# A change to a kernel

A Trainium2 kernel in raw Bass. Each change is traced through the code before it is run; then its result is given, and at the end why.

## The inputs

From the reference program:

~~~python
D_MODEL = 1024
BATCH = 1
SEQ = 512
DEPTH = 1
D_MIX = D_MODEL
D_MLSTM = D_MIX // 2
D_POOL = D_MIX - D_MLSTM
N_MLSTM_HEADS = 4
HEAD_DIM = D_MLSTM // N_MLSTM_HEADS
POOL_WINDOWS = (2, 4, 8, 16)
N_POOL_GROUPS = len(POOL_WINDOWS)
POOL_GROUP_DIM = D_POOL // N_POOL_GROUPS
N_DIRS = 2
N_GATE_COLS = N_DIRS * 2 * N_MLSTM_HEADS
D_IN_PROJ = 4 * D_MLSTM + N_GATE_COLS + D_POOL
D_FF = 4 * D_MODEL
CHUNK = 128
EPS = 1e-6
SSD_EXPAND = 2
D_INNER = SSD_EXPAND * D_MODEL
SSD_HEAD_DIM = 64
SSD_HEADS = D_INNER // SSD_HEAD_DIM
SSD_GROUPS = 4
SSD_HEADS_PER_GROUP = SSD_HEADS // SSD_GROUPS
SSD_STATE = 128
SSD_CONV = 4
SSD_CHUNK = 128
SSD_CONV_DIM = D_INNER + 2 * SSD_GROUPS * SSD_STATE
MLA_HEADS = 16
MLA_Q_LORA = 256
MLA_KV_LORA = 128
MLA_NOPE = 64
MLA_ROPE = 32
MLA_QK_DIM = MLA_NOPE + MLA_ROPE
MLA_V_DIM = 64
MLA_WIDTH = MLA_HEADS * MLA_V_DIM
ROPE_THETA = 10000.0
ATTN_Q_BLOCK = 128
D_FF_2 = 2816
FFN_CONV = 3
NORM_EPS = 1e-6
OFF_Z = D_INNER
def setup_inputs(seed=0):
    out = dict(first_inputs(seed))
    for name, value in second_inputs(seed + 1).items():
        if name != "x":
            out[name + "_2"] = value
    return out
def setup_inputs(seed=0):
    import zlib
    import numpy as np
    out = dict(_drawn_inputs(seed))
    spreads = {}
    factors = {'b_igate': 8.0,
     'g_head': 4.433,
     'norm_mix_g_2': 3.298,
     'conv_ssd_b_2': 4.123,
     'ssd_norm_g_2': 19.63,
     'q_a_norm_g_2': 8.0,
     'kv_a_norm_g_2': 8.0,
     'q_norm_g_2': 8.0,
     'k_norm_g_2': 8.0,
     'gate_b_2': 8.0,
     'norm_ffn_g_2': 11.54,
     'conv_ffn_b_2': 12.9,
     'd_skip_2': 42.096}
    for name, (base, spread) in spreads.items():
        noise = np.random.default_rng([zlib.crc32(name.encode()), seed]).standard_normal(out[name].shape)
        drawn = base * np.exp(spread * noise) if base else spread * noise
        out[name] = __import__('jax').numpy.asarray(drawn.astype(out[name].dtype))
    for name, factor in factors.items():
        out[name] = (out[name] * factor).astype(out[name].dtype)
    return out
~~~

## The kernel

This version passes the check below. Parts that the changes do not touch are left out, as marked.

~~~python
import numpy as np
import concourse.bass as bass
import concourse.mybir as mybir
P = 128
S = 512
D = 1024
KT = D // P
TOK = S // P
EPS = 1e-6
H1, DH = 4, 128
G1 = 36
WINDOWS = (2, 4, 8, 16)
SSD_H, SSD_P, SSD_G, XS_T, BC_T, TAPS = 32, 64, 4, 16, 8, 4
QH, QK, NOPE, ROPE, VD = 16, 96, 64, 32, 64
HU = 8
UP_T, TAPS_F = 22, 3
PAD = 8
SLAB = 16 * P
PHASES = [("u", 2), ("q", 2), ("k", 2), ("v", 2), ("o", 2), ("out", 4), ("ff1a", 8), ("ff2a", 8), ("ff1b", 8),
          ("ff2b", 8), ("misc", 2), ("xbc", 12), ("z", 8), ("gates", 8), ("ssd", 8), ("uq", 2), ("ukv", 2),
          ("mla", 4), ("wo", 4), ("upa", 16), ("downa", 8), ("upb", 6), ("downb", 4)]
WIDE = ("ff2a", "ff2b", "ssd", "downa")
OWN_BANKS = ("uq", "ukv")
SLAB0, SLABS, FREED, N_SLABS, _freed, _freed_wide = {}, {}, {}, 0, 0, 2
# ... lines 25 to 29 left out
    elif _name not in OWN_BANKS:
        FREED[_name], _freed = _freed, _freed + 2 * _n
COLS, N_COLS = {}, 0
# ... lines 33 to 39 left out
def build(nc, x_d, slabs_d, ada_d, cols_d, gate_w_d, pool_w_d, consts_d, inv_d, rope_d, qkg_d, out_d):
    f32, f32r, bf16 = mybir.dt.float32, mybir.dt.float32r, mybir.dt.bfloat16
    ALU, ACT, AX = mybir.AluOpType, mybir.ActivationFunctionType, mybir.AxisListType
    base = (nc.sbuf_base + 31) // 32 * 32
    K = 1024
    def at(name, shape, dt, offset):
        return nc.alloc_sbuf_tensor_at(name, [P] + shape, dt, offset=base + offset)
# ... lines 47 to 51 left out
    h_hi, h_lo = h[:, 0:KT, :], h[:, KT:, :]
    A = 96 * K
    Z = A + 106 * K
# ... lines 55 to 62 left out
    small = at("small", [16], f32, Z + 4224)
    eps, c_act = small[:, 0:1], small[:, 8:16]
    mean = at("mean", [P], f32, Z + 4288)
    ones = at("ones", [P], f32, Z + 4800)
    kr_col = at("kr_col", [TOK, ROPE], f32, Z + 5312)
    sq = at("sq", [2, S], f32, A + 93 * K)
    rs = at("rs", [S], f32, A + 97 * K)
    t0 = at("t0", [S], f32, A + 99 * K)
    t1 = at("t1", [S], f32, A + 101 * K)
    ADA_AT = [0, 8, 16, 24, 32, 40, 53, 69] + [0, 8, 16, 24, 53, 16, 24, 53] + [0, 8, 16, 40] * 2
    ada_chunk = [at(f"ada_chunk_{n}", [2048], f32, A + k * K) for n, k in enumerate(ADA_AT)]
    ada_sum = [at(f"ada_sum_{n}", [2048], f32, A + k * K) for n, k in enumerate((61, 61, 32))]
    UW = S + 2 * PAD
# ... lines 76 to 101 left out
    xbc = at("xbc", [XS_T + BC_T, S], f32, A)
    qa = at("qa", [3, S], f32, A + 48 * K)
# ... lines 104 to 110 left out
    acum = at("acum", [S], f32, A + 103 * K)
    nac_col = at("nac_col", [TOK, SSD_H], f32, A + 105 * K)
    dt_col = at("dt_col", [TOK, SSD_H], f32, A + 105 * K + 512)
    rope = at("rope", [2, TOK, ROPE // 2], f32, A + 87 * K)
    qk_g = at("qk_g", [2, QK], f32, A + 104 * K)
    zt = at("zt", [S], f32, A + 54 * K)
    ys_hi = at("ys_hi", [XS_T, S], f32r, A + 56 * K)
    ys_lo = at("ys_lo", [XS_T, S], f32r, A)
    mix = at("mix", [8, S], f32, A + 32 * K)
    gm = at("gm", [8, S], f32, A + 88 * K)
    q2 = at("q2", [QH, S], f32, 64 * K)
    k2 = at("k2", [QH, S], f32, A)
    v2 = at("v2", [TOK, QH * VD], f32, A + 56 * K)
    qn_hi = at("qn_hi", [3, S], f32r, A + 72 * K)
    qn_lo = at("qn_lo", [3, S], f32r, A + 78 * K)
    tt_at = [at(f"tt_{k}", [HU, QK], f32, A + k * K) for k in (48, 51, 56, 72)]
    tsq = at("tsq", [HU, QK], f32, A + 84 * K)
# ... lines 128 to 131 left out
    mx = at("mx", [2, 3, TOK], f32, A + 87 * K + 768)
    att = at("att", [QH, S], f32r, 64 * K)
    ao = at("ao", [S], f32, A + 53 * K)
    mt = at("mt", [S], f32, A + 84 * K)
    mm_hi = at("mm_hi", [8, S], f32r, A)
    mm_lo = at("mm_lo", [8, S], f32r, A + 16 * K)
    sq_l = at("sq_l", [2, S], f32, A + 56 * K)
    rs_l = at("rs_l", [S], f32, A + 60 * K)
    t0_l = at("t0_l", [S], f32, A + 62 * K)
    t1_l = at("t1_l", [S], f32, A + 64 * K)
    fpad = at("fpad", [2, S + 4], f32, A + 64 * K)
    facc = at("facc", [2, S], f32, A + 70 * K)
    fgate = at("fgate", [S], f32, A + 74 * K)
    fa = at("fa", [S], f32, A + 76 * K)
    banks = [nc.alloc_psum_tensor(f"bank{n}", [P, S], f32) for n in range(8)]
    sems = {}
    def sem(name):
        if name not in sems:
            sems[name] = nc.alloc_semaphore(name)
        return sems[name]
    def col(name, n=0, first=0, rows=P):
        return cols[first:first + rows, bass.ds(COLS[name] + n, 1)]
    class Steps:
        def __init__(self, eng, name):
            self.eng, self.sem, self.n, self.turn, self.per = eng, sem(name), 0, 0, 0
        def __call__(self, ins):
            self.n += 1
            ins.then_inc(self.sem, 1)
            self.eng.wait_ge(self.sem, self.per * self.turn + self.n)
        def tell(self, ins, name, value):
            ins.then_inc(sem(name), 1)
            self.eng.wait_ge(sem(name), value)
        def loop(self, turn, per):
            self.turn, self.per, self.start = turn, per, self.n
        def end(self, turns):
            assert self.n - self.start == self.per, (self.n - self.start, self.per)
            self.n, self.turn, self.per = self.start + self.per * turns, 0, 0
    def spans(back):
        out, used = [], 0
        for j in range(TOK):
            lo, hi = (0, P * (j + 1)) if back else (P * j, S)
            out.append((j, lo, hi, used))
            used += hi - lo
        return out
    def paired(back):
        out, used = [], 0
        for j in (1, 0, 2, 3) if back else (0, 1, 3, 2):
            lo, hi = (0, P * (j + 1)) if back else (P * j, S)
            out.append((j, lo, hi, used))
            used += hi - lo
        return out
    def diagonals(a, back):
        first, wide = (P, a[:, 2 * P:]) if back else (7 * P, a[:, 0:8 * P])
        wide = wide.rearrange("p (r c) -> p r c", r=2)
        near = a[:, first:first + 2 * P].rearrange("p (r c) -> p r c", r=2)
        far = wide[:, :, 3 * P:] if back else wide[:, :, 0:P]
        return far, near
    pool_banks, head_banks = [banks[n] for n in (5, 6, 7, 5)], [banks[n] for n in (4, 7, 2, 3)]
    def tt(n):
        return tt_at[3 if n % 3 == 2 and n >= 8 else n % 3]
    def score_place(j):
        return ((1, 0), (2, 0), (3, 0), (3, 256))[j]
    block = nc.Block()
    with block:
        @block.sync
        def _(sp):
            sp.dma_start(cols[:], cols_d).then_inc(sem("cols_in"), 16)
# ... lines 199 to 214 left out
        def _(pool):
            def split(slot, nth):
                pool.tensor_tensor(w_hi[:, slot, :], raw[:, slot, :], ones[:, 0:1].to_broadcast([P, SLAB]),
                                   ALU.mult).then_inc(sem("w_head"), 1)
                pool.wait_ge(sem("w_head"), nth)
                pool.tensor_tensor(w_lo[:, slot, :], raw[:, slot, :], w_hi[:, slot, :].bitcast(f32),
                                   ALU.subtract).then_inc(sem("w_split"), 1)
# ... lines 222 to 232 left out
        def _(act):
            do = Steps(act, "act_step")
            n_sq, n_root = 0, 0
            def fn(out, in_, f, **kw):
                return act.activation(out, in_, f, **kw)
            def tile_ready(name, t):
                act.wait_ge(sem("tile_done"), 2 * SLAB0[name] + t + 1)
            def free(ins, name, t):
                do.tell(ins, "bank_free", FREED[name] + t + 1)
            def squares(tiles, buf):
                nonlocal n_sq
                for tile in tiles:
                    if n_sq >= 2:
                        act.wait_ge(sem("sq_used"), n_sq - 1)
                    n_sq += 1
                    do.tell(fn(buf[:, (n_sq - 1) % 2, :], tile, ACT.Square), "sq_ready", n_sq)
            def root(buf, totals=None):
                nonlocal n_root
                if totals is None:
                    act.wait_ge(sem("sq_used"), n_sq)
                else:
                    act.wait_ge(sem("total_used"), totals)
                if n_root:
                    act.wait_ge(sem("root_used"), n_root)
                n_root += 1
                do.tell(fn(buf[:], banks[7][:], ACT.Sqrt, bias=eps), "root_ready", n_root)
            def norm():
                squares([x[:, k, :] for k in range(KT)], sq)
                root(rs)
            def heads(stage, shift=None):
                for k in range(KT):
                    n = KT * (stage - 1) + k + 1
                    act.wait_ge(sem("h_scaled"), n)
                    src = (t0, t1)[k % 2]
                    if shift is None:
                        do.tell(fn(h_hi[:, k, :], src[:], ACT.Copy), "h_head", n)
                    else:
                        do.tell(fn(h_hi[:, k, :], src[:], ACT.Identity, bias=mod[:, shift + k:shift + k + 1]), "h_head", n)
            def ada_load(n):
                act.dma_start(ada_chunk[n][:], ada_d[n, :, :]).then_inc(sem(f"ada_in{n}"), 16)
# ... lines 273 to 365 left out
            def conv_in(i, t):
                act.wait_ge(sem("tile_done"), 4 * i + 2 * SLAB0["xbc"] + t + 1)
                if not isinstance(i, int) or 4 * i + t > 1:
                    act.wait_ge(sem("conv_done"), 4 * i + t - 1)
                do.tell(fn(cpad[:, t % 2, TAPS - 1:TAPS - 1 + S], banks[t % 2][:], ACT.Copy), "bank_free",
                        4 * i + FREED["xbc"] + t + 1)
            def conv_out(i, t):
                act.wait_ge(sem("conv_done"), 4 * i + t + 1)
                do.tell(fn(xbc[:, 4 * i + t, :], cacc[:, t % 2, :], ACT.Silu), "xbc_ready", 4 * i + t + 1)
# ... lines 375 to 387 left out
            do.tell(fn(kr_col[:], banks[6][:].rearrange("p (t g) -> p t g", t=TOK)[:, :, 64:64 + ROPE], ACT.Copy),
                    "dt_col_ready", 1)
            def half_tanh(pair):
                act.wait_ge(sem("tile_done"), 2 * SLAB0["z"] + pair + 1)
                if pair:
                    act.wait_ge(sem("z_used"), pair)
                do.tell(fn(zt[:], banks[0][:], ACT.Tanh, scale=0.5), "z_tanh", pair + 1)
            for hd in range(SSD_H):
                act.wait_ge(sem("diagonal_made"), hd + 1)
                e2 = p2[:, hd % 2, :]
                for j, lo, hi, used in paired(0):
                    if j < TOK - 1:
                        do(fn(e2[:, used + P:used + hi - lo], banks[4 + hd % 2][:, lo + P:hi], ACT.Exp, bias=nac_col[:, j, hd:hd + 1]))
                two, two_more = diagonals(e2, 0)
                do(fn(two, two, ACT.Exp))
                do.tell(fn(two_more, two_more, ACT.Exp), "e2_made", hd + 1)
                if hd % 2 == 0 and hd:
                    half_tanh(hd // 2 - 1)
            half_tanh(XS_T - 1)
            act.wait_ge(sem("z_used"), XS_T)
            for g in range(SSD_G):
                squares([xbc[:, 4 * g + k, :] for k in range(4)], sq)
                root(rs)
            act.wait_ge(sem("root_used"), 4 + SSD_G)
            for t in range(16):
                tile_ready("gates", t)
                free(fn(mix[:, t, :] if t < 8 else gm[:, t - 8, :], banks[t % 2][:], ACT.Sigmoid, bias=col("gate_b", t)),
                     "gates", t)
            act.wait_ge(sem("mix_made"), 8)
            act.dma_start(rope[:], rope_d).then_inc(sem("rope_in"), 16)
            act.dma_start(qk_g[:], qkg_d).then_inc(sem("rope_in"), 16)
            squares([qa[:, k, :] for k in range(2)], sq_l)
            root(rs_l)
            squares([qa[:, 2, :]], sq_l)
            root(rs_l)
            def unit_in(n):
                keys, c, tok = n // 8, n // 4 % 2, n % 4
                if n % 2:
                    act.wait_ge(sem("tile_done"), 2 * (SLAB0["uq"] + n // 4) + n % 4 // 2 + 1)
                else:
                    act.wait_ge(sem("unit_done"), n // 2 + 1)
                if n >= 3:
                    act.wait_ge(sem("heads_turned"), n - 2)
                for half in range(2):
                    bank = banks[2 * (n % 2) + half]
                    part = slice(4 * half, 4 * half + 4)
                    if keys:
                        src = bank[:].rearrange("p (h e) -> p h e", h=4)
                        do(fn(tt(n)[:, part, 0:NOPE], src[:, :, 0:NOPE], ACT.Copy))
                        h0 = VD * (8 * c + 4 * half)
                        do(fn(v2[:, tok, h0:h0 + 4 * VD].rearrange("p (h e) -> p h e", h=4), src[:, :, NOPE:], ACT.Copy))
                        do(fn(tt(n)[:, part, NOPE:QK],
                              kr_col[:, tok, :].unsqueeze(1).to_broadcast([P, 4, ROPE]), ACT.Copy))
                    else:
                        do(fn(tt(n)[:, part, :], bank[:, 0:4 * QK].rearrange("p (h e) -> p h e", h=4), ACT.Copy))
                do.tell(fn(tsq[:], tt(n)[:], ACT.Square), "unit_squared", n + 1)
            def unit_out(n):
                keys, c, tok = n // 8, n // 4 % 2, n % 4
                act.wait_ge(sem("heads_turned"), n + 1)
                for half in range(2):
                    h0 = 8 * c + 4 * half
                    ins = fn((k2 if keys else q2)[0:QK, h0:h0 + 4, P * tok:P * tok + P],
                             banks[4 + 2 * (n % 2) + half][0:QK, :].rearrange("p (h t) -> p h t", h=4), ACT.Copy)
                    if half:
                        do.tell(ins, "heads_ready", n + 1)
                    else:
                        do(ins)
            act.wait_ge(sem("qn_made"), 3)
            def unit_root(n):
                act.wait_ge(sem("unit_summed"), n + 1)
                do.tell(fn(stat[:, n % 2, 1, :], stat[:, n % 2, 0, :], ACT.Sqrt, scale=1.0 / QK, bias=eps), "unit_root", n + 1)
# ... lines 459 to 504 left out
        def _(dve):
            do = Steps(dve, "dve_step")
            n_root = 0
            def free(ins, name, t, which="bank_free"):
                do.tell(ins, which, FREED[name] + t + 1)
            def split(hi, lo, src):
                do(dve.tensor_copy(hi, src))
                return dve.tensor_tensor(lo, src, hi.bitcast(f32), ALU.subtract)
            def inverse_root(buf):
                nonlocal n_root
                n_root += 1
                dve.wait_ge(sem("root_ready"), n_root)
                do(dve.reciprocal(buf[:], buf[:]))
            def add_to_x(name, gate=None, wide=False, total=0, chunk=None):
                for m in range(KT):
                    if chunk is not None:
                        add_chunk(chunk + m)
                    s = SLAB0[name] + (m if wide else m // 2)
                    dve.wait_ge(sem("tile_done"), 2 * s + (2 if wide else m % 2 + 1))
                    bank = banks[(2 if wide else 0) + m % 2]
                    if gate is None:
                        ins = dve.tensor_tensor(x[:, m, :], bank[:], x[:, m, :], ALU.add)
                    else:
                        ins = dve.scalar_tensor_tensor(x[:, m, :], bank[:], mod[:, gate + m:gate + m + 1], x[:, m, :],
                                                       ALU.mult, ALU.add)
                    free(ins, name, m, "bank_free_wide" if wide else "bank_free")
                    if total:
                        square, acc = (sq[:, n, :] for n in range(2))
                        if m == 0:
                            do(dve.tensor_tensor(acc, x[:, m, :], x[:, m, :], ALU.mult))
                        else:
                            do(dve.tensor_tensor(square, x[:, m, :], x[:, m, :], ALU.mult))
                            ins = dve.tensor_tensor(acc, acc, square, ALU.add)
                            if m < KT - 1:
                                do(ins)
                            else:
                                do.tell(ins, "total_ready", total)
            def add_chunk(n):
                acc = ada_sum[n // KT][:]
                dve.wait_ge(sem(f"ada_in{n}"), 16)
                if n % KT == 0:
                    ins = dve.tensor_scalar(acc, ada_chunk[n][:], c_act[:, 0:1], None, ALU.mult)
                else:
                    ins = dve.scalar_tensor_tensor(acc, ada_chunk[n][:], c_act[:, n % KT:n % KT + 1], acc, ALU.mult, ALU.add)
                do.tell(ins, "ada_used", n + 1)
            def mod_third(third, mean_of):
                dve.wait_ge(sem("mod_done"), third + 1)
                part = slice(16 * third, 16 * third + 16)
                first = COLS["b_ada"] + 16 * third
                do(dve.scalar_tensor_tensor(mod[:, part], banks[4][:, 0:16], float(mean_of), cols[:, first:first + 16],
                                            ALU.mult, ALU.add))
            def mod_gain(first, scale, name):
                do(dve.scalar_tensor_tensor(gain[:, first:first + KT], mod[:, scale:scale + KT], 1.0,
                                            cols[:, COLS[name]:COLS[name] + KT], ALU.add, ALU.mult))
            def modulated(stage, scale, shift=None):
                inverse_root(rs)
                first = KT * (stage - 1)
                def scaled(k):
                    do.tell(dve.scalar_tensor_tensor((t0, t1)[k % 2][:], x[:, k, :], scale(k), rs[:], ALU.mult, ALU.mult),
                            "h_scaled", first + k + 1)
                scaled(0)
                for k in range(KT):
                    if k + 1 < KT:
                        scaled(k + 1)
                    dve.wait_ge(sem("h_head"), first + k + 1)
                    src, head = (t0, t1)[k % 2][:], h_hi[:, k, :].bitcast(f32)
                    if shift is None:
                        ins = dve.tensor_tensor(h_lo[:, k, :], src, head, ALU.subtract)
                    else:
                        ins = dve.scalar_tensor_tensor(h_lo[:, k, :], src, mod[:, shift + k:shift + k + 1], head,
                                                       ALU.add, ALU.subtract)
                    do.tell(ins, "h_ready", first + k + 1)
                do.tell(dve.tensor_copy(small[:, 2:3], small[:, 0:1]), "root_used", n_root)
# ... lines 578 to 610 left out
            def scan(out, data0, data1, first, op0, op1, initial):
                rows_ = slice(first, first + H1)
                turn = slice(None, None, -1) if first else slice(None)
                do(dve.tensor_tensor_scan(out[rows_, turn], data0[rows_, turn], data1[rows_, turn], initial, op0, op1))
# ... lines 615 to 645 left out
            def weighted(n):
                head, back = n // 2, n % 2
                place = p1[:, back, :]
                dve.wait_ge(sem("e1_made"), n + 1)
                dve.wait_ge(sem("s1_done"), head + 1)
                for j, lo, hi, used in paired(back):
                    part = place[:, used:used + hi - lo]
                    do(dve.scalar_tensor_tensor(part, part, 1.0, banks[j][:, lo:hi], ALU.min, ALU.mult))
                keep = (keep_low if back else keep_up).unsqueeze(1).to_broadcast([P, 2, P])
                two, two_more = diagonals(place, back)
                do(dve.tensor_tensor(two, two, keep, ALU.mult))
                do.tell(dve.tensor_tensor(two_more, two_more, keep, ALU.mult), "p1_made", n + 1)
            def normalised(n):
                head, back = n // 2, n % 2
                dve.wait_ge(sem("pv1_done"), n + 1)
                do(dve.scalar_tensor_tensor(den1[:], banks[6][:], -1.0, floor1[:, back, :], ALU.mult, ALU.max))
                do(dve.tensor_tensor(den1[:], den1[:], banks[6][:], ALU.max))
                do(dve.reciprocal(den1[:], den1[:]))
                do.tell(dve.tensor_tensor(t1[:] if back else hm[:, head, :], banks[5][:], den1[:], ALU.mult), "h1_made", n + 1)
                if back:
                    do.tell(dve.tensor_tensor(hm[:, head, :], hm[:, head, :], t1[:], ALU.add), "hm_made", head + 1)
# ... lines 667 to 702 left out
            do.tell(dve.tensor_copy(small[:, 2:3], small[:, 0:1]), "root_used", n_root)
# ... lines 704 to 721 left out
            with dve.Fori(0, SLABS["xbc"] // 2) as i:
                do.loop(i, 4 * (TAPS - 1))
                for t in range(4):
                    n = 4 * i + t
                    dve.wait_ge(sem("bank_free"), 4 * i + FREED["xbc"] + t + 1)
                    if t >= 2:
                        dve.wait_ge(sem("xbc_ready"), 4 * i + t - 1)
# ... lines 729 to 741 left out
            for n in range(TOK * 4):
# ... lines 743 to 745 left out
                do.tell(dve.tensor_tensor(xdt[:, tok, S * quad:S * quad + S].rearrange("p (h e) -> p h e", h=8),
                                          banks[n % 4][:].rearrange("p (h e) -> p h e", h=8), scale, ALU.mult),
                        "xdt_made", n + 1)
            def gated_pair(pair):
                y = xbc[:, pair, :]
                dve.wait_ge(sem("pv2_done"), 2 * pair + 2)
                do.tell(dve.scalar_tensor_tensor(y, y, col("d_skip", pair), banks[6 + pair % 2][:], ALU.mult, ALU.add),
                        "ys_made", pair + 1)
                dve.wait_ge(sem("z_tanh"), pair + 1)
                free(dve.scalar_tensor_tensor(zt[:], zt[:], 1.0, banks[0][:], ALU.add, ALU.mult), "z", pair)
                do.tell(dve.scalar_tensor_tensor(y, zt[:], 0.5, y, ALU.mult, ALU.mult), "z_used", pair + 1)
            def diagonal_exponents(hd):
                dve.wait_ge(sem("bc2_done"), hd + 1)
                if hd >= 2:
                    dve.wait_ge(sem("pv2_done"), hd - 1)
                for nth, (j, lo, hi, used) in enumerate(paired(0)):
                    ins = dve.tensor_scalar(p2[:, hd % 2, used:used + P], banks[4 + hd % 2][:, lo:lo + P], nac_col[:, j, hd:hd + 1],
                                            0.0, ALU.add, ALU.min)
                    if nth < TOK - 1:
                        do(ins)
                    else:
                        do.tell(ins, "diagonal_made", hd + 1)
            diagonal_exponents(0)
            for hd in range(SSD_H):
# ... lines 770 to 777 left out
                    do(dve.tensor_tensor(two, two, keep, ALU.mult))
                    do.tell(dve.tensor_tensor(two_more, two_more, keep, ALU.mult), "sm_made", g + 1)
                dve.wait_ge(sem("e2_made"), hd + 1)
                do.tell(dve.tensor_tensor(p2[:, hd % 2, :], p2[:, hd % 2, :], sm[:], ALU.mult), "p2_made", hd + 1)
                if hd % 2 == 0 and hd:
                    gated_pair(hd // 2 - 1)
                if hd + 1 < SSD_H:
                    diagonal_exponents(hd + 1)
            gated_pair(XS_T - 1)
            do.tell(dve.memset(mean[:], 1.0 / (4 * P)), "mean_set", 3)
            for g in range(SSD_G):
                inverse_root(rs)
                for k in range(4 * g, 4 * g + 4):
                    do(dve.scalar_tensor_tensor(t1[:], xbc[:, k, :], col("ssd_g", k), rs[:], ALU.mult, ALU.mult))
                    ins = split(ys_hi[:, k, :], ys_lo[:, k, :], t1[:])
                    if k % 4 < 3:
                        do(ins)
                    else:
                        do.tell(ins, "root_used", n_root)
            dve.wait_ge(sem("bank_free"), FREED["gates"] + 16)
            for m in range(8):
                dve.wait_ge(sem("tile_done"), 2 * (SLAB0["ssd"] + m) + 2)
                do.tell(dve.tensor_tensor(mix[:, m, :], mix[:, m, :], banks[2 + m % 2][:], ALU.mult), "bank_free_wide",
                        FREED["ssd"] + m + 1)
                do.tell(dve.tensor_copy(small[:, 2:3], small[:, 0:1]), "mix_made", m + 1)
            do.tell(dve.memset(mean[:], 1.0 / (2 * P)), "mean_set", 4)
            for first, n in ((0, 2), (2, 1)):
                inverse_root(rs_l)
                for k in range(first, first + n):
                    do(dve.scalar_tensor_tensor(t1_l[:], qa[:, k, :], col("qa_g", k), rs_l[:], ALU.mult, ALU.mult))
                    do.tell(split(qn_hi[:, k, :], qn_lo[:, k, :], t1_l[:]), "qn_made", k + 1)
                if first == 0:
                    do.tell(dve.memset(mean[:], 1.0 / P), "mean_set", 5)
                do.tell(dve.tensor_copy(small[:, 2:3], small[:, 0:1]), "root_used", n_root)
            dve.wait_ge(sem("rope_in"), 32)
            def unit_sums(n):
                dve.wait_ge(sem("unit_squared"), n + 1)
                do.tell(dve.tensor_reduce(stat[:, n % 2, 0, :], tsq[:], AX.X, ALU.add), "unit_summed", n + 1)
            unit_sums(0)
            for n in range(16):
# ... lines 818 to 831 left out
            def maxima(hd):
                for i, lo, hi, used in spans(1):
                    dve.wait_ge(sem("s3_done"), TOK * hd + i + 1)
                    top, bias = (mx[:, hd % 2, n, i:i + 1] for n in range(2))
                    do(dve.tensor_reduce(top, banks[i][:, 0:hi], AX.X, ALU.max))
                    do.tell(dve.tensor_scalar(bias, top, -QK ** -0.5, None, ALU.mult), "max_made", TOK * hd + i + 1)
            maxima(0)
            for step in range(QH + 2):
# ... lines 840 to 848 left out
                if step >= 2 and step % 2:
                    pair = step // 2 - 1
                    dve.wait_ge(sem("pv3_done"), 2 * pair + 2)
                    do(dve.tensor_copy(ao[:], banks[7][:]))
                    do.tell(split(att[:, 2 * pair, :], att[:, 2 * pair + 1, :], ao[:]), "att_made", pair + 1)
            for m in range(8):
                dve.wait_ge(sem("tile_done"), 2 * SLAB0["mla"] + m + 1)
                free(dve.tensor_tensor(mt[:], gm[:, m, :], banks[m % 2][:], ALU.mult), "mla", m)
                do(dve.tensor_tensor(mix[:, m, :], mix[:, m, :], mt[:], ALU.add))
                do.tell(split(mm_hi[:, m, :], mm_lo[:, m, :], mix[:, m, :]), "mm_made", m + 1)
            do.tell(dve.memset(mean[:], 1.0 / D), "mean_set", 6)
            add_to_x("wo", total=3)
            modulated(4, lambda k: col("g_ffn2", k))
            do.tell(dve.memset(fpad[:], 0.0), "fpad_zeroed", 1)
            for up, done in (("upa", 0), ("upb", 16)):
                with dve.Fori(0, SLABS[up] // 2) as i:
                    do.loop(i, 2 * (2 * TAPS_F - 1 + 2))
                    for slot in range(2):
# ... lines 867 to 893 left out
        def _(pe):
            n_sq = 0
            def three(out, w, a, start, stop):
                pe.matmul(out, w[0], a[0], start=start, stop=False)
                pe.matmul(out, w[0], a[1], start=False, stop=False)
                return pe.matmul(out, w[1], a[0], start=False, stop=stop)
            def weights(slot, tile, n=1):
                part = slice(P * tile, P * (tile + n))
                return w_hi[:, slot, part], w_lo[:, slot, part]
            def product(name, hi, lo, kt=KT, slots=(0, 1), stage=None):
                wide = name in WIDE
                bank0, which = (2, "bank_free_wide") if wide else (0, "bank_free")
                def turn(i, slots=slots):
                    for slot in slots:
                        pe.wait_ge(sem("w_split"), 2 * i + SLAB0[name] + slot + 1)
                        for m in range(1 if wide else 2):
                            t = slot if wide else 2 * slot + m
                            per = 2 if wide else 4
                            before = FREED[name] + t - 1
                            if not isinstance(i, int) or before > 0:
                                pe.wait_ge(sem(which), per * i + before)
                            for k in range(kt):
                                last = three(banks[bank0 + t % 2][:], weights(slot, (16 if wide else KT) * m + k),
                                             (hi[:, k, :], lo[:, k, :]), k == 0, k == kt - 1)
                            last.then_inc(sem("tile_done"), 2 if wide else 1)
                if stage is not None:
                    pe.wait_ge(sem("w_split"), SLAB0[name] + 1)
                    if FREED[name]:
                        pe.wait_ge(sem("bank_free"), FREED[name])
                    for k in range(KT):
                        pe.wait_ge(sem("h_ready"), KT * (stage - 1) + k + 1)
                        for m in range(2):
                            last = three(banks[m][:], weights(0, KT * m + k), (hi[:, k, :], lo[:, k, :]), k == 0, k == KT - 1)
                            if k == KT - 1:
                                last.then_inc(sem("tile_done"), 1)
                    turn(0, (1,))
                elif SLABS[name] == 2:
                    turn(0)
                if SLABS[name] > 2:
                    with pe.Fori(0 if stage is None else 1, SLABS[name] // 2) as i:
                        turn(i)
            def sum_squares(n, buf, bank=banks[7]):
                nonlocal n_sq
                for k in range(n):
                    pe.wait_ge(sem("sq_ready"), n_sq + 1)
                    pe.matmul(bank[:], mean[:], buf[:, n_sq % 2, :], start=k == 0, stop=k == n - 1)\
                      .then_inc(sem("sq_used"), 1)
                    n_sq += 1
            def total_square(n):
                pe.wait_ge(sem("total_ready"), n)
                pe.matmul(banks[7][:], mean[:], sq[:, 1, :], start=True, stop=True).then_inc(sem("total_used"), 1)
            def mod_sums(third):
                pe.wait_ge(sem("ada_used"), KT * (third + 1))
                for m in range(16):
                    last = pe.matmul(banks[4][:, m:m + 1], ada_sum[third][:, P * m:P * m + P], mean[:, 0:1], start=True, stop=True)
                last.then_inc(sem("mod_done"), 1)
            def row(n, count):
                return ident[0:count, n:n + 1].to_broadcast([count, P])
# ... lines 952 to 966 left out
            for c in range(2):
# ... lines 968 to 976 left out
                if c == 0:
                    pe.wait_ge(sem("a_col_ready"), 1)
                    pe.wait_ge(sem("mean_set"), 1)
                    mod_sums(1)
                    pe.wait_ge(sem("pool_w_in"), 16)
# ... lines 982 to 987 left out
            def broadcasts(n):
                r = 32 * (n % 2) + n // 2
                if n:
                    pe.wait_ge(sem("e1_made"), n)
                pe.matmul(banks[4][:], row(r, G1), neg_max[0:G1, :], start=True, stop=True)
                pe.matmul(banks[7][:], row(r, G1), neg_m[0:G1, :], start=True, stop=True).then_inc(sem("bc1_done"), 1)
            def head_scores(head):
                for j in range(TOK):
                    last = pe.matmul(banks[j][:], qk[:, 4 + head, P * j:P * j + P], qk[:, head, :], start=True, stop=True)
                last.then_inc(sem("s1_done"), 1)
# ... lines 998 to 1022 left out
            product("out", y_hi, y_lo)
            pe.wait_ge(sem("mean_set"), 2)
            mod_sums(2)
            total_square(1)
# ... lines 1027 to 1040 left out
            last.then_inc(sem("dt_turned"), 1)
            pe.wait_ge(sem("xbc_ready"), XS_T + BC_T)
            for n in range(TOK * 4):
                tok, quad = n // 4, n % 4
# ... lines 1045 to 1050 left out
            def running_sums(hd):
                bank = banks[4 + hd % 2]
                if hd >= 2:
                    pe.wait_ge(sem("e2_made"), hd - 1)
                pe.matmul(bank[:], row(hd, 32), acum[0:32, :], start=True, stop=True).then_inc(sem("bc2_done"), 1)
            def group_scores(g):
                if g:
                    pe.wait_ge(sem("sm_made"), g)
                for j, lo, hi, used in spans(0):
                    bank, first = score_place(j)
                    last = pe.matmul(banks[bank][:, first:first + hi - lo], xbc[:, XS_T + g, P * j:P * j + P],
                                     xbc[:, XS_T + SSD_G + g, lo:hi], start=True, stop=True)
                last.then_inc(sem("s2_done"), 1)
            def z_tile(pair):
                slab, m = SLAB0["z"] + pair // 2, pair % 2
                pe.wait_ge(sem("w_split"), slab + 1)
                if pair:
                    pe.wait_ge(sem("bank_free"), FREED["z"] + pair)
                for k in range(KT):
                    last = three(banks[0][:], weights(slab % 2, KT * m + k), (h_hi[:, k, :], h_lo[:, k, :]), k == 0, k == KT - 1)
                last.then_inc(sem("tile_done"), 1)
            group_scores(0)
            running_sums(0)
            for hd in range(SSD_H):
# ... lines 1075 to 1081 left out
                pe.wait_ge(sem("p2_made"), hd + 1)
                if hd % 2 == 0 and pair >= 2:
                    pe.wait_ge(sem("ys_made"), pair - 1)
                out = banks[6 + pair % 2][64 * (hd % 2):64 * (hd % 2) + 64, :]
                for nth, (j, lo, hi, used) in enumerate(paired(0)):
                    last = pe.matmul(out[:, lo:hi], xdt[:, j, SSD_P * hd:SSD_P * hd + SSD_P], p2[:, hd % 2, used:used + hi - lo],
                                     start=nth == 0, stop=nth == TOK - 1)
                last.then_inc(sem("pv2_done"), 1)
            pe.wait_ge(sem("mean_set"), 3)
            for g in range(SSD_G):
                sum_squares(4, sq)
            pe.wait_ge(sem("bank_free"), FREED["gates"])
            product("gates", h_hi, h_lo)
            pe.wait_ge(sem("root_used"), 4 + SSD_G)
            product("ssd", ys_hi, ys_lo, 16)
            pe.wait_ge(sem("mean_set"), 4)
            sum_squares(2, sq_l)
            pe.wait_ge(sem("mean_set"), 5)
            sum_squares(1, sq_l)
            pe.wait_ge(sem("qn_made"), 3)
            pe.wait_ge(sem("bank_free"), FREED["gates"] + 16)
            def unit(n):
                keys, tok, slot = n // 8, slice(P * (n % 4), P * (n % 4) + P), n // 4 % 2
                pe.wait_ge(sem("w_split"), SLAB0["uq"] + n // 4 + 1)
                if n >= 2:
                    pe.wait_ge(sem("unit_squared"), n - 1)
                width = S if keys else 4 * QK
                for half in range(2):
                    for k in range(1 if keys else 2):
                        first = (0 if keys else 2 * width * k) + width * half
                        kk = 2 if keys else k
                        last = three(banks[2 * (n % 2) + half][:, 0:width], (qn_hi[:, kk, tok], qn_lo[:, kk, tok]),
                                     (w_hi[:, slot, first:first + width], w_lo[:, slot, first:first + width]),
                                     k == 0, bool(keys) or k == 1)
                last.then_inc(sem("tile_done" if n % 2 else "unit_done"), 1)
            def turn_heads(n):
                pe.wait_ge(sem("heads_scaled"), n + 1)
                if n >= 2:
                    pe.wait_ge(sem("heads_ready"), n - 1)
                for hh in range(HU):
                    last = pe.transpose(banks[4 + 2 * (n % 2) + hh // 4][0:QK, P * (hh % 4):P * (hh % 4) + P],
                                        tt(n)[:, hh, :], ident)
                last.then_inc(sem("heads_turned"), 1)
# ... lines 1125 to 1131 left out
            def scores(hd):
                for i, lo, hi, used in spans(1):
                    if hd:
                        pe.wait_ge(sem("p3_made"), TOK * (hd - 1) + i + 1)
                    pe.matmul(banks[i][:, 0:hi], q2[0:QK, hd, P * i:P * i + P], k2[0:QK, hd, 0:hi], start=True, stop=False)
                    pe.matmul(banks[i][:, P * i:hi], ident16, causal16, start=False, stop=True)\
                      .then_inc(sem("s3_done"), 1)
            def turn_probabilities(hd):
                if hd:
                    pe.wait_ge(sem("pt_made"), hd)
                for i, lo, hi, used in spans(1):
                    pe.wait_ge(sem("p3_scaled"), TOK * hd + i + 1)
                    for j in range(i + 1):
                        bank, first = ((4, 0), (5, 0), (6, 0), (5, 384))[j]
                        last = pe.transpose(banks[bank][:, first + P * (i - j):first + P * (i - j) + P],
                                            p3[hd % 2][:, used + P * j:used + P * j + P], ident)
                last.then_inc(sem("p3_turned"), 1)
            def weighted_values(hd):
                pair = hd // 2
                pe.wait_ge(sem("pt_made"), hd + 1)
                if hd % 2 == 0 and pair:
                    pe.wait_ge(sem("att_made"), pair)
                out = banks[7][64 * (hd % 2):64 * (hd % 2) + 64, :]
                for j, lo, hi, used in spans(0):
                    last = pe.matmul(out[:, lo:hi], v2[:, j, VD * hd:VD * hd + VD], pt[hd % 2][:, used:used + hi - lo],
                                     start=j == 0, stop=j == TOK - 1)
                last.then_inc(sem("pv3_done"), 1)
# ... lines 1159 to 1164 left out
                if step >= 2:
                    weighted_values(step - 2)
            pe.wait_ge(sem("att_made"), 8)
            product("mla", att[:, 0:16:2, :], att[:, 1:16:2, :])
            pe.wait_ge(sem("mm_made"), 8)
            product("wo", mm_hi, mm_lo)
            pe.wait_ge(sem("mean_set"), 6)
            total_square(3)
            product("upa", h_hi, h_lo, stage=4)
            pe.wait_ge(sem("fa_made"), 16)
            product("downa", a_hi, a_lo, 16)
            product("upb", h_hi, h_lo)
            pe.wait_ge(sem("fa_made"), UP_T)
            product("downb", a_hi, a_lo, UP_T - 16)
def kernel(**inputs):
    import concourse.bacc as bacc
    from concourse.bass_utils import run_bass_kernel_spmd
    f = {name: np.asarray(a) for name, a in inputs.items()}
    one = {name: (a[0] if name not in ("x", "c", "g_final") else a) for name, a in f.items()}
    def pairs(w):
        n = w.shape[1] // 256
        kt = w.shape[0] // P
        out = np.zeros((n, P, 2, KT, P), w.dtype)
        out[:, :, :, :kt] = w.reshape(kt, P, n, 2, P).transpose(2, 1, 3, 0, 4)
        return out.reshape(n, P, SLAB)
    def wides(w):
        return w.reshape(16, P, KT, P).transpose(2, 1, 0, 3).reshape(KT, P, SLAB)
    def tiles(a):
        return a.reshape(-1, P).T
    w_in, w_in2 = one["w_in"], one["w_in_2"]
# ... lines 1195 to 1225 left out
    def rows32(a):
        out = np.zeros((P, 1), a.dtype)
        out[0:32, 0] = a
        return out
# ... lines 1230 to 1237 left out
               "qa_g": tiles(one["q_a_norm_g_2"]), "kva_g": tiles(one["kv_a_norm_g_2"]), "gate_b": tiles(one["gate_b_2"]),
# ... lines 1239 to 1242 left out
    at = np.arange(P)
# ... lines 1244 to 1257 left out
    drams = [nc.dram_tensor(name, a.shape, mybir.dt.from_np(a.dtype), kind="ExternalInput").ap() for name, a in arrays.items()]
    out = nc.dram_tensor("out", (P, KT, S), mybir.dt.float32, kind="ExternalOutput").ap()
# ... lines 1260 to 1263 left out
~~~

## The check

Each version is built for the chip and then run in the instruction-level simulator with its race detector on. The run must end, and the outputs must be finite and agree with the reference within bounds. A version can fail by a data race, a semaphore race, a deadlock, NaN or inf, wrong values, a read of memory that it has not written, or a refusal by the build. The simulator fills memory that was never written with NaN and refuses most reads of bytes that still belong to an earlier tile.

## Change 1, to the kernel above

~~~diff
--- before.py
+++ after.py
@@ -114,6 +114,9 @@
     rope = at("rope", [2, TOK, ROPE // 2], f32, A + 87 * K)
     qk_g = at("qk_g", [2, QK], f32, A + 104 * K)
     zt = at("zt", [S], f32, A + 54 * K)
+    rs_g = at("rs_g", [SSD_G, S], f32, A + 97 * K)
+    sq_l = at("sq_l", [3, S], f32, A + 88 * K)
+    rs_l = at("rs_l", [2, S], f32, A + 88 * K)
     ys_hi = at("ys_hi", [XS_T, S], f32r, A + 56 * K)
     ys_lo = at("ys_lo", [XS_T, S], f32r, A)
     mix = at("mix", [8, S], f32, A + 32 * K)
@@ -135,10 +138,6 @@
     mt = at("mt", [S], f32, A + 84 * K)
     mm_hi = at("mm_hi", [8, S], f32r, A)
     mm_lo = at("mm_lo", [8, S], f32r, A + 16 * K)
-    sq_l = at("sq_l", [2, S], f32, A + 56 * K)
-    rs_l = at("rs_l", [S], f32, A + 60 * K)
-    t0_l = at("t0_l", [S], f32, A + 62 * K)
-    t1_l = at("t1_l", [S], f32, A + 64 * K)
     fpad = at("fpad", [2, S + 4], f32, A + 64 * K)
     facc = at("facc", [2, S], f32, A + 70 * K)
     fgate = at("fgate", [S], f32, A + 74 * K)
@@ -189,6 +188,11 @@
     pool_banks, head_banks = [banks[n] for n in (5, 6, 7, 5)], [banks[n] for n in (4, 7, 2, 3)]
     def tt(n):
         return tt_at[3 if n % 3 == 2 and n >= 8 else n % 3]
+    group_banks, latent_banks = [banks[n] for n in (1, 2, 3, 4)], [banks[n] for n in (5, 6)]
+    def group_total(g):
+        return xbc[:, XS_T + g, :]
+    def group_square(pair):
+        return xbc[:, XS_T + (SSD_G if pair % 4 else 0) + pair // 4, :]
     def score_place(j):
         return ((1, 0), (2, 0), (3, 0), (3, 256))[j]
     block = nc.Block()
@@ -392,6 +396,11 @@
                 if pair:
                     act.wait_ge(sem("z_used"), pair)
                 do.tell(fn(zt[:], banks[0][:], ACT.Tanh, scale=0.5), "z_tanh", pair + 1)
+            def pair_square(pair):
+                act.wait_ge(sem("z_used"), pair + 1)
+                if pair % 4 >= 2:
+                    act.wait_ge(sem("square_added"), pair - pair // 4 - 1)
+                do.tell(fn(group_square(pair), xbc[:, pair, :], ACT.Square), "pair_squared", pair + 1)
             for hd in range(SSD_H):
                 act.wait_ge(sem("diagonal_made"), hd + 1)
                 e2 = p2[:, hd % 2, :]
@@ -403,23 +412,28 @@
                 do.tell(fn(two_more, two_more, ACT.Exp), "e2_made", hd + 1)
                 if hd % 2 == 0 and hd:
                     half_tanh(hd // 2 - 1)
+                    if hd > 2:
+                        pair_square(hd // 2 - 2)
             half_tanh(XS_T - 1)
-            act.wait_ge(sem("z_used"), XS_T)
+            for pair in range(XS_T - 2, XS_T):
+                pair_square(pair)
+            for k in range(3):
+                do.tell(fn(sq_l[:, k, :], qa[:, k, :], ACT.Square), "latent_squares", k + 1)
             for g in range(SSD_G):
-                squares([xbc[:, 4 * g + k, :] for k in range(4)], sq)
-                root(rs)
-            act.wait_ge(sem("root_used"), 4 + SSD_G)
+                act.wait_ge(sem("group_mean"), g + 1)
+                do.tell(fn(rs_g[:, g, :], group_banks[g][:], ACT.Sqrt, bias=eps), "group_root", g + 1)
+            act.wait_ge(sem("latent_mean"), 2)
+            for n, width in enumerate((2 * P, P)):
+                do.tell(fn(rs_l[:, n, :], latent_banks[n][:], ACT.Sqrt, scale=4 * P / width, bias=eps), "latent_root", n + 1)
             for t in range(16):
                 tile_ready("gates", t)
+                if t == 8:
+                    act.wait_ge(sem("latents_scaled"), 3)
                 free(fn(mix[:, t, :] if t < 8 else gm[:, t - 8, :], banks[t % 2][:], ACT.Sigmoid, bias=col("gate_b", t)),
                      "gates", t)
             act.wait_ge(sem("mix_made"), 8)
             act.dma_start(rope[:], rope_d).then_inc(sem("rope_in"), 16)
             act.dma_start(qk_g[:], qkg_d).then_inc(sem("rope_in"), 16)
-            squares([qa[:, k, :] for k in range(2)], sq_l)
-            root(rs_l)
-            squares([qa[:, 2, :]], sq_l)
-            root(rs_l)
             def unit_in(n):
                 keys, c, tok = n // 8, n // 4 % 2, n % 4
                 if n % 2:
@@ -754,6 +768,12 @@
                 dve.wait_ge(sem("z_tanh"), pair + 1)
                 free(dve.scalar_tensor_tensor(zt[:], zt[:], 1.0, banks[0][:], ALU.add, ALU.mult), "z", pair)
                 do.tell(dve.scalar_tensor_tensor(y, zt[:], 0.5, y, ALU.mult, ALU.mult), "z_used", pair + 1)
+            def add_square(pair):
+                if pair % 4:
+                    dve.wait_ge(sem("pair_squared"), pair + 1)
+                    total = group_total(pair // 4)
+                    do.tell(dve.tensor_tensor(total, total, group_square(pair), ALU.add), "square_added", pair - pair // 4)
+            do.tell(dve.memset(mean[:], 1.0 / (4 * P)), "mean_set", 3)
             def diagonal_exponents(hd):
                 dve.wait_ge(sem("bc2_done"), hd + 1)
                 if hd >= 2:
@@ -781,34 +801,33 @@
                 do.tell(dve.tensor_tensor(p2[:, hd % 2, :], p2[:, hd % 2, :], sm[:], ALU.mult), "p2_made", hd + 1)
                 if hd % 2 == 0 and hd:
                     gated_pair(hd // 2 - 1)
+                    if hd > 2:
+                        add_square(hd // 2 - 2)
                 if hd + 1 < SSD_H:
                     diagonal_exponents(hd + 1)
             gated_pair(XS_T - 1)
-            do.tell(dve.memset(mean[:], 1.0 / (4 * P)), "mean_set", 3)
+            for pair in range(XS_T - 2, XS_T):
+                add_square(pair)
             for g in range(SSD_G):
-                inverse_root(rs)
+                dve.wait_ge(sem("group_root"), g + 1)
+                do(dve.reciprocal(rs_g[:, g, :], rs_g[:, g, :]))
                 for k in range(4 * g, 4 * g + 4):
-                    do(dve.scalar_tensor_tensor(t1[:], xbc[:, k, :], col("ssd_g", k), rs[:], ALU.mult, ALU.mult))
-                    ins = split(ys_hi[:, k, :], ys_lo[:, k, :], t1[:])
-                    if k % 4 < 3:
-                        do(ins)
-                    else:
-                        do.tell(ins, "root_used", n_root)
+                    do(dve.scalar_tensor_tensor(zt[:], xbc[:, k, :], col("ssd_g", k), rs_g[:, g, :], ALU.mult, ALU.mult))
+                    do.tell(split(ys_hi[:, k, :], ys_lo[:, k, :], zt[:]), "ys_split", k + 1)
+            for n, first, last in ((0, 0, 2), (1, 2, 3)):
+                dve.wait_ge(sem("latent_root"), n + 1)
+                do(dve.reciprocal(rs_l[:, n, :], rs_l[:, n, :]))
+                for k in range(first, last):
+                    do.tell(dve.scalar_tensor_tensor(qa[:, k, :], qa[:, k, :], col("qa_g", k), rs_l[:, n, :], ALU.mult, ALU.mult),
+                            "latents_scaled", k + 1)
             dve.wait_ge(sem("bank_free"), FREED["gates"] + 16)
             for m in range(8):
                 dve.wait_ge(sem("tile_done"), 2 * (SLAB0["ssd"] + m) + 2)
                 do.tell(dve.tensor_tensor(mix[:, m, :], mix[:, m, :], banks[2 + m % 2][:], ALU.mult), "bank_free_wide",
                         FREED["ssd"] + m + 1)
                 do.tell(dve.tensor_copy(small[:, 2:3], small[:, 0:1]), "mix_made", m + 1)
-            do.tell(dve.memset(mean[:], 1.0 / (2 * P)), "mean_set", 4)
-            for first, n in ((0, 2), (2, 1)):
-                inverse_root(rs_l)
-                for k in range(first, first + n):
-                    do(dve.scalar_tensor_tensor(t1_l[:], qa[:, k, :], col("qa_g", k), rs_l[:], ALU.mult, ALU.mult))
-                    do.tell(split(qn_hi[:, k, :], qn_lo[:, k, :], t1_l[:]), "qn_made", k + 1)
-                if first == 0:
-                    do.tell(dve.memset(mean[:], 1.0 / P), "mean_set", 5)
-                do.tell(dve.tensor_copy(small[:, 2:3], small[:, 0:1]), "root_used", n_root)
+            for k in range(3):
+                do.tell(split(qn_hi[:, k, :], qn_lo[:, k, :], qa[:, k, :]), "qn_made", k + 1)
             dve.wait_ge(sem("rope_in"), 32)
             def unit_sums(n):
                 dve.wait_ge(sem("unit_squared"), n + 1)
@@ -856,7 +875,7 @@
                 free(dve.tensor_tensor(mt[:], gm[:, m, :], banks[m % 2][:], ALU.mult), "mla", m)
                 do(dve.tensor_tensor(mix[:, m, :], mix[:, m, :], mt[:], ALU.add))
                 do.tell(split(mm_hi[:, m, :], mm_lo[:, m, :], mix[:, m, :]), "mm_made", m + 1)
-            do.tell(dve.memset(mean[:], 1.0 / D), "mean_set", 6)
+            do.tell(dve.memset(mean[:], 1.0 / D), "mean_set", 4)
             add_to_x("wo", total=3)
             modulated(4, lambda k: col("g_ffn2", k))
             do.tell(dve.memset(fpad[:], 0.0), "fpad_zeroed", 1)
@@ -900,7 +919,7 @@
             def weights(slot, tile, n=1):
                 part = slice(P * tile, P * (tile + n))
                 return w_hi[:, slot, part], w_lo[:, slot, part]
-            def product(name, hi, lo, kt=KT, slots=(0, 1), stage=None):
+            def product(name, hi, lo, kt=KT, slots=(0, 1), stage=None, between=None):
                 wide = name in WIDE
                 bank0, which = (2, "bank_free_wide") if wide else (0, "bank_free")
                 def turn(i, slots=slots):
@@ -927,10 +946,14 @@
                             if k == KT - 1:
                                 last.then_inc(sem("tile_done"), 1)
                     turn(0, (1,))
+                elif between is not None:
+                    turn(0, (0,))
+                    between()
+                    turn(0, (1,))
                 elif SLABS[name] == 2:
                     turn(0)
                 if SLABS[name] > 2:
-                    with pe.Fori(0 if stage is None else 1, SLABS[name] // 2) as i:
+                    with pe.Fori(0 if stage is None and between is None else 1, SLABS[name] // 2) as i:
                         turn(i)
             def sum_squares(n, buf, bank=banks[7]):
                 nonlocal n_sq
@@ -1088,16 +1111,22 @@
                                      start=nth == 0, stop=nth == TOK - 1)
                 last.then_inc(sem("pv2_done"), 1)
             pe.wait_ge(sem("mean_set"), 3)
-            for g in range(SSD_G):
-                sum_squares(4, sq)
+            def group_means(groups):
+                for g in groups:
+                    pe.wait_ge(sem("square_added"), 3 * (g + 1))
+                    pe.matmul(group_banks[g][:], mean[:], group_total(g), start=True, stop=True).then_inc(sem("group_mean"), 1)
+            def last_means():
+                group_means([SSD_G - 1])
+                pe.wait_ge(sem("latent_squares"), 3)
+                for n, tiles in enumerate(((0, 1), (2,))):
+                    for k in tiles:
+                        last = pe.matmul(latent_banks[n][:], mean[:], sq_l[:, k, :], start=k == tiles[0], stop=k == tiles[-1])
+                    last.then_inc(sem("latent_mean"), 1)
+            group_means(range(SSD_G - 1))
             pe.wait_ge(sem("bank_free"), FREED["gates"])
-            product("gates", h_hi, h_lo)
-            pe.wait_ge(sem("root_used"), 4 + SSD_G)
+            product("gates", h_hi, h_lo, between=last_means)
+            pe.wait_ge(sem("ys_split"), XS_T)
             product("ssd", ys_hi, ys_lo, 16)
-            pe.wait_ge(sem("mean_set"), 4)
-            sum_squares(2, sq_l)
-            pe.wait_ge(sem("mean_set"), 5)
-            sum_squares(1, sq_l)
             pe.wait_ge(sem("qn_made"), 3)
             pe.wait_ge(sem("bank_free"), FREED["gates"] + 16)
             def unit(n):
@@ -1168,7 +1197,7 @@
             product("mla", att[:, 0:16:2, :], att[:, 1:16:2, :])
             pe.wait_ge(sem("mm_made"), 8)
             product("wo", mm_hi, mm_lo)
-            pe.wait_ge(sem("mean_set"), 6)
+            pe.wait_ge(sem("mean_set"), 4)
             total_square(3)
             product("upa", h_hi, h_lo, stage=4)
             pe.wait_ge(sem("fa_made"), 16)
~~~

### Trace

1. Diff, in order.
- `rs_g` [4,512] f32 at A+97K (8 KiB); `sq_l` moves to A+88K with three tiles; `rs_l` at A+88K with two tiles; `t0_l` and `t1_l` are removed.
- `group_banks` are banks 1, 2, 3, 4; `latent_banks` are banks 5, 6. `group_total` and `group_square` reuse `xbc` tiles 16..23.
- ACT: new `pair_square`, latent squares, `group_root`, `latent_root`, and a wait on `latents_scaled` at gate t=8. The four group roots, two latent roots and the waits `z_used` 16 and `root_used` 8 go.
- DVE: `add_square`, an earlier `memset` of `mean`, scaling through `rs_g` and `zt`, `qa` scaled in place, `mean_set` renumbered.
- PE: `product` gains `between`; `group_means`, `last_means`; waits on `ys_split` and `mean_set` 4.

2. Are the `xbc` tiles 16..23 free for sums? Pair 0 squares into tile 16, pairs 1..3 into tile 20. Group 0's scores read tiles 16 and 20. `pair_square(0)` waits `z_used` 1, which follows `pv2_done` 2, hence `p2_made`, hence the DVE's `sm`, which needs the scores. For g=3, pair 12 waits `z_used` 13, after head 25, by which time group 3's scores are consumed. No reader is overtaken.

3. Counts of `square_added`. Pair 1 tells 1, pair 2 tells 2, pair 3 tells 3, pair 5 tells 4, pair 15 tells 12. `pair_square(2)` waits 2-0-1=1, `pair_square(6)` waits 6-1-1=4, `pair_square(14)` waits 10, told by pair 13, and `pair_square(15)` waits 11. Each protects the shared square tile from the previous unread square. `group_means` waits 3, 6, 9, 12. All agree.

4. Can the ACT and DVE loops block each other? At hd=6 the ACT runs `half_tanh(2)` (needs `z_used` 2, told by the DVE at hd=4), then `pair_square(1)` (also `z_used` 2). The DVE at hd=6 needs `z_tanh` 3, then `pair_squared` 2, both of which the ACT reaches. At hd=30 the pairs are 14 and 13. After the loop the ACT gives `z_tanh` 16 before its last squares; the DVE gives `z_used` 16 before `add_square(14)`. No cycle appears.

5. Does the earlier `mean` memset overtake a reader? It comes after the `xdt` loop, whose last wait is behind PE products following the earlier mean matmuls; the Trainium skill's TensorE page has matmuls complete in program order. Lines 1027 to 1040 are left out, but they stand before the `xdt` products on the same queue. `mean_set` then runs 3, 4, and PE waits 3 and 4. The value 1/(4P) serves the groups (512 channels); the latents correct it with `scale=4 * P / width`: 2 for 256, 4 for 128, which is right.

6. SBUF aliases. `rs_g[3]` lies at 103..105K, over `acum`; its write follows `group_mean` 4, after every `running_sums` on PE. `sq_l` at 88..94K is written after `pair_square(15)`, hence after `z_used` 16 and `pv2_done` 32, so buffers of the head loop are finished (`p2` and `sm` addresses are left out). `rs_l` over `sq_l` follows `latent_mean` 2, when all three latent squares were read. `gm[0]` over `rs_l` follows `latents_scaled` 3. `gm[4..7]` over `rs_g` follows too, since the DVE finishes the groups before the latents. `mix` over tiles 16..23 is written after `group_mean` 4. `ys_lo[k]` over `xbc[k]` is written after `zt` took that tile and after its square. `qk_g` at 104K loads after `mix_made` 8. All are ordered.

7. Which PSUM tenants precede the new means? Banks 1..3 held scores, read before `p2_made` 32, which PE waited for. Bank 4 held head 30's sums and bank 5 head 31's, both also read by then. Bank 6 held pair 14, read by the DVE before `square_added` 12. So the writes of the means are safe against the past.

8. Who overwrites the means afterwards? `group_means(range(SSD_G - 1))` writes banks 1, 2, 3. Then comes `product("gates", h_hi, h_lo, between=last_means)`, which first runs `turn(0, (0,))`. Slot 0 has m=0 and m=1, so t=0 and t=1, and the target is `banks[bank0 + t % 2]`: bank 0, then bank 1. Bank 1 is `group_banks[0]`.
The ACT reads bank 1 in `fn(rs_g[:, g, :], group_banks[g][:], ACT.Sqrt, bias=eps)` at g=0. Does any PE wait lie between that read and t=1's first matmul?
- `w_split` on the first gates slab: tells of weights only.
- `pe.wait_ge(sem("bank_free"), FREED["gates"])`: met by the sixteenth free of z, told inside `gated_pair(15)`.
- For t=1, `before = FREED["gates"] + 0`, the same value. It asks for no gate tile to be freed; t=2 is the first to need a gate free.

9. Does the z free imply the Sqrt? The reverse holds: `pair_square(15)` on the ACT waits `z_used` 16, told after that free, and the Sqrt of group 0 stands behind `pair_square(15)` and three latent squares. So when PE passes the `bank_free` wait, the ACT has still to square a pair, square three latents and then read bank 1. PE meanwhile has only t=0's 24 matmuls in front. Its own `group_mean` increment tells the ACT to start; nothing comes back. The old PE flow had means in bank 7, which gates never touch. Left-out lines cannot name `group_root`, a new semaphore, and no printed wait does so for PE. The write at t=1 and the ACT read of bank 1 are unordered.

10. The other group banks: bank 2 and 3 are rewritten by `ssd`, after `ys_split` 16, which follows all `group_root` values. Bank 4 is written in `between`, after t=0 and t=1, with no later early tenant. Banks 5 and 6 next serve `turn_heads`, after `qn_made`. Only bank 1 is exposed.

11. Remaining: `n_root` falls by six on the ACT and on the DVE, so `root_ready` and `root_used` stay paired. `ys_split` reaches 16, `qn_made` 3. `between` runs slot 0, means, slot 1, then `Fori` from 1, so no gate slab repeats. New DVE operands are f32 SBUF, legal; the ACT reads PSUM, legal.

12. One fault was found: gate tile t=1 overwrites bank 1 with no order against the ACT's Sqrt of group 0's mean. The Trainium skill's PSUM page calls such accesses to one bank a collision with no arbitration. Whichever is first in time, a detector that follows semaphores should report it; wrong values would come only if t=0 finishes early. No deadlock or refusal stands ahead of it. Forecast: a data race on PSUM bank 1.

Verdict before the run: it fails with a data race (chance of passing: 9 in 100).

### Result

The version failed with a data race.

~~~text
PsumBankConflict: PSUM bank conflict (core 0): Activation READ(bank1) and the earlier PE WRITE(bank1) both use PSUM bank 1, partitions 0-31, and nothing orders them: the earlier instruction is PE instruction #3847 and engine Activation is only synchronized with PE instructions through #3811.
Prior Instruction I-8660 :  PE Matmult out=[dt.float32@bank1_set:[[512, 128], [1, 512]]] in=[dt.float32r@h_53_set+1536:[[8192, 128], [1, 512]], dt.float32r@w_hi_51_set+1408:[[4096, 128], [1, 128]]] start_tensor_calc=False stop_tensor_calc=False tile_size=(128, 128) tile_position=(0, 0) 
Current Instruction I-1355 : ACT Activation wait:S[group_mean]>=1 out=[dt.float32@rs_g_136_set:[[2048, 128], [1, 512]]] in=[dt.float32@bank1_set:[[512, 128], [1, 512]], dt.float32@small_60_set:[[16, 128], [1, 1]], 1, 0] func=ActivationFunctionType.Sqrt  update:S[group_root]++1
~~~

## Trying a fix

Step 8 found it: PE #3847 is gates tile t=1 writing bank 1, and I-1355 is the `group_root` Sqrt, ordered only to #3811, the first `group_mean`. The groups need banks outside 0 and 1; bank 7 suits group 3, which waits `square_added` 12.

~~~diff
--- before.py
+++ after.py
@@ -189,5 +189,5 @@
     def tt(n):
         return tt_at[3 if n % 3 == 2 and n >= 8 else n % 3]
-    group_banks, latent_banks = [banks[n] for n in (1, 2, 3, 4)], [banks[n] for n in (5, 6)]
+    group_banks, latent_banks = [banks[n] for n in (2, 3, 4, 7)], [banks[n] for n in (5, 6)]
     def group_total(g):
         return xbc[:, XS_T + g, :]
~~~

Gates keep banks 0 and 1 alone. Groups 0 to 2 take banks 2, 3 and 4, whose scores and sums were read before `p2_made` 32. Group 3 takes bank 7 after `square_added` 12, which follows the read of pair 15. Later writers stand behind `ys_split` 16 or `qn_made` 3. No count changes. The remaining risk is a later alias or left-out line that this race hid, so a pass is likely. Chance of passing: 88 in 100.

The patched version passed the check.

By the diff, gates tile t=1 and the group 0 read no longer share a bank, and the run finds no other fault. It does not test each new tenancy alone, and the patched version was not run on a chip. The patch cures the fault, adds no wait, and gives up no overlap and no part of the change. "The groups need banks outside 0 and 1" is too strong: a PE wait for `group_root` 1 before t=1's first matmul would also order the pair.

## Why change 1 failed

Before the change the means lay in bank 7, which gates do not use, so PE could leave its wait for `root_used` until after gates, before `ssd`. On a chip the Sqrt could take a gate partial sum, and the Trainium skill's PSUM page says that simultaneous accesses raise `PSUM_COLLISION` and spoil the read (not run).

The trace in hindsight. Steps 8 and 9 decided it, and they hold. Steps 5, 6 and 7 leaned in part on left-out lines: the waits around the `xdt` products, the addresses of `p2` and `sm`, and the scores' reader. The patched version, which differs from the failing one in the bank list alone, passed, so the check finds no fault at those places. Step 10's exposure of bank 1 alone fits that result.

To carry over. When a result moves to another PSUM bank, find the next write into that bank and check that some wait in front of it, a free count or another, is met only after the new reader. A count reached before that reader runs protects only the earlier tenant.
